# A change to a kernel

A Trainium2 kernel in Tile. Each change is traced through the code before it is run; then its result is given, and at the end why.

## The inputs

From the reference program:

~~~python
D_MODEL = 1024
BATCH = 1
SEQ = 512
DEPTH = 2
DEC_BATCH = 1
DEC_SEQ = 64
PAST_LEN = 256
CHUNK = 64
N_META = 16
RMS_EPS = 1e-6
N_HEADS = 8
HEAD_DIM = 64
ATTN_WIDTH = N_HEADS * HEAD_DIM
ROT_DIM = HEAD_DIM // 4
ROPE_THETA = 500000.0
IDX_HEADS = 4
IDX_DIM = 64
TOPK_MAX = 256
QBLOCK = 128
PAD_CHUNK = 2 ** 30
LRU_WIDTH = 512
LRU_BLOCKS = 8
LRU_BLOCK_DIM = LRU_WIDTH // LRU_BLOCKS
CONV_WIDTH = 4
LRU_C = 8.0
POOL_WIDTH = 512
POOL_WINDOWS = (2, 4, 8, 16)
POOL_GROUPS = 4
POOL_GROUP_DIM = POOL_WIDTH // POOL_GROUPS
POOL_HIST = 15
N_BRANCH = 3
BRANCH_WIDTH = 512
COL_SIZES = (ATTN_WIDTH, ATTN_WIDTH, ATTN_WIDTH, ATTN_WIDTH, IDX_HEADS * IDX_DIM, IDX_DIM, IDX_HEADS,
             LRU_WIDTH, LRU_WIDTH, POOL_WIDTH, POOL_WIDTH, N_BRANCH * D_MODEL)
N_IN = 4 * ATTN_WIDTH + IDX_HEADS * IDX_DIM + IDX_DIM + IDX_HEADS + 2 * LRU_WIDTH + 2 * POOL_WIDTH + N_BRANCH * D_MODEL
kernel_name = 'hybrid_dsa_rglru_pool_stream_step'
~~~

The reference program's inputs, by name, type and shape:

~~~text
x_prompt: float32 [1, 512, 1024]
x_sample: float32 [1, 64, 1024]
cache_k: float32 [2, 1, 256, 8, 64]
cache_v: float32 [2, 1, 256, 8, 64]
cache_kidx: float32 [2, 1, 256, 64]
state_conv: float32 [2, 1, 3, 512]
state_lru: float32 [2, 1, 512]
state_pool: float32 [2, 1, 15, 512]
meta_tokens: float32 [16, 1024]
norm_g: float32 [2, 1024]
w_in: float32 [2, 1024, 7492]
conv_w: float32 [2, 4, 512]
conv_b: float32 [2, 512]
lru_wa: float32 [2, 8, 64, 64]
lru_ba: float32 [2, 512]
lru_wx: float32 [2, 8, 64, 64]
lru_bx: float32 [2, 512]
lru_lambda: float32 [2, 512]
pool_w: float32 [2, 4, 128, 128]
pool_scale: float32 [2, 512]
w_branch_out: float32 [2, 3, 512, 1024]
w_out: float32 [2, 1024, 1024]
final_norm_g: float32 [1024]
~~~

## The kernel

This version passes the check below. Parts that the changes do not touch are left out, as marked.

~~~python
from contextlib import ExitStack
import numpy as np
import concourse.bacc as bacc
import concourse.bass as bass
import concourse.tile as tile
from concourse import mybir
from concourse.bass_utils import run_bass_kernel_spmd
F32 = mybir.dt.float32
F32R = mybir.dt.float32r
BF16 = mybir.dt.bfloat16
AF = mybir.ActivationFunctionType
ALU = mybir.AluOpType
L = 2
D = 1024
NM = 16
SEQ = 512
NP = NM + SEQ
NS = 64
NT = NP + NS
PAST = 256
NH = 8
EPS = 1e-6
MASKED = -3.0e38
TAKEN = -3.3e38
SWAP = [i ^ 8 if i < 16 else i for i in range(32)]
TILES = [(0, 128), (128, 128), (256, 128), (384, 128), (512, 80)]
NPRM = 112
O_CW, O_CB, O_BA, O_BX, O_LAM, O_PS, O_H0, O_CS, O_PH = 0, 16, 20, 24, 28, 32, 36, 40, 52
LOOK_DMA = 6
LOOK_SPLIT = 3
NRAW = 3
NSPL = 3
RATE_LRU = 0.4
RATE_ATT = 0.53
RATE_EARLY = 0.2
def dve(cols, ops):
    return cols / 0.96 + 150 * ops
class Side:
    def __init__(self, rate):
        self.rate = rate
        self.queues = []
        self.credit = 0.0
    def add(self, gen):
        self.queues.append(gen)
    def spend(self, ns):
        self.credit = self.credit + ns * self.rate if self.queues else 0.0
        while self.credit > 0 and self.queues:
            self.step()
    def step(self):
        try:
            self.credit -= next(self.queues[0])
        except StopIteration:
            self.queues.pop(0)
    def drain(self):
        while self.queues:
            self.step()
def build(ctx, tc, ap):
    nc = tc.nc
    pool = lambda name, bufs, **kw: ctx.enter_context(tc.tile_pool(name=name, bufs=bufs, **kw))
    const = pool("const", 1)
    lay = pool("lay", 1)
    xp = pool("xp", 1)
    big = pool("big", 3)
    yp = pool("yp", 1)
    wraw = pool("wraw", NRAW)
    wspl = pool("wspl", NSPL)
    tmp = pool("tmp", 1)
    ep = pool("ep", 3)
    sm = pool("sm", 6)
    lp = pool("lp", 2)
    psa = pool("psa", 3, space=bass.MemoryType.PSUM)
    psq = pool("psq", 2, space=bass.MemoryType.PSUM)
# ... lines 73 to 75 left out
    ident = const.tile([128, 128], F32)
    ones = const.tile([1, 128], F32)
    nc.gpsimd.memset(ones, 1.0)
    rope_c = const.tile([128, NT], F32)
    rope_s = const.tile([128, NT], F32)
    rcnt = const.tile([128, 4, 15], F32)
    prm = const.tile([128, L, NPRM], F32)
    mhalf = const.tile([128, 1], F32)
    nc.gpsimd.memset(mhalf, -0.5)
    vrem = const.tile([128, 4, 4, 128], F32)
    qiz = const.tile([128, 4, 128], F32)
    nc.gpsimd.memset(qiz, 0.0)
    hb = const.tile([128, L, 8], F32)
    psh = const.tile([128, L, 4], F32)
    sp = const.tile([128, 2, L, 4], F32)
    def setup_params():
        nc.vector.tensor_scalar(hb, prm[:, :, O_BA:O_BA + 8], 0.5, None, op0=ALU.mult)
        nc.vector.tensor_scalar(psh, prm[:, :, O_PS:O_PS + 4], 0.5, None, op0=ALU.mult)
        lam = prm[:, :, O_LAM:O_LAM + 4]
        t = [const.tile([128, L, 4], F32, name=f"spt{i}") for i in range(6)]
        nc.vector.scalar_tensor_tensor(t[0], lam, -1.0, lam, op0=ALU.mult, op1=ALU.max)
        nc.scalar.activation(t[1], t[0], AF.Exp, scale=-1.0)
        nc.vector.tensor_scalar(t[2], t[1], 2.0, None, op0=ALU.add)
        nc.vector.reciprocal(t[2], t[2])
        nc.vector.tensor_mul(t[2], t[2], t[1])
        nc.vector.tensor_mul(t[3], t[2], t[2])
        nc.vector.tensor_scalar(t[4], t[3], 1.0 / 17, 1.0 / 15, op0=ALU.mult, op1=ALU.add)
        for n in (13, 11, 9, 7, 5, 3, 1):
            nc.vector.tensor_mul(t[4], t[4], t[3])
            nc.vector.tensor_scalar(t[4], t[4], 1.0 / n, None, op0=ALU.add)
        nc.vector.scalar_tensor_tensor(t[4], t[4], 2.0, t[2], op0=ALU.mult, op1=ALU.mult)
        nc.vector.tensor_scalar(t[5], lam, -1.0, 0.0, op0=ALU.mult, op1=ALU.max)
        nc.vector.tensor_add(t[4], t[4], t[5])
        nc.vector.tensor_scalar(sp[:, 0], t[4], 4.0, None, op0=ALU.mult)
        nc.vector.tensor_scalar(sp[:, 1], t[4], -4.0, None, op0=ALU.mult)
    side = Side(RATE_ATT)
    side_lru = Side(RATE_LRU)
    def spend(ns):
        side_lru.spend(ns)
        side.spend(ns)
    slots = []
    for l in range(L):
        def tchunk(src, ks):
            out = []
            for a, b in ks:
                out.append((src[:, a:b, :], (b - a) * src.shape[2]))
            return out
        s_v = [tchunk(ap["wv"][l], [(0, 4), (4, 8)]), tchunk(ap["wvk"][l], [(0, 3), (3, 6), (6, 8)])]
        s_c = [[(ap["wc"][l, i], 1024)] for i in range(54)]
        s_b = [[[(ap["wb"][l, b, i], 1024)] for i in range(4)] for b in range(3)]
        s_o = [tchunk(ap["wo"][l, i], [(0, 4), (4, 8)]) for i in range(4)]
        slots.append(dict(v=s_v, c=s_c, b=s_b, o=s_o))
    C_QI, C_K, C_Q, C_XB, C_GB, C_XC, C_GC, C_GA, C_GM = 0, 2, 6, 10, 14, 18, 22, 26, 30
# ... lines 129 to 152 left out
    def prefetch(i):
        while done[0] < min(i + LOOK_DMA, len(flat)):
            n = done[0]
            src, size = flat[n]
            r = wraw.tile([128, 1024], F32, name="wr")
# ... lines 158 to 163 left out
        while done[1] < min(i + LOOK_SPLIT, len(flat)):
            n = done[1]
            r, size = w_raw.pop(n), flat[n][1]
            h = wspl.tile([128, 1024], F32R, name="wh")
            lo = wspl.tile([128, 1024], F32R, name="wl")
# ... lines 169 to 172 left out
    def take(ch):
        i = first[id(ch)]
        prefetch(i + len(ch) - 1)
        return [(w_hi.pop(i + n), w_lo.pop(i + n), ch[n][1]) for n in range(len(ch))]
    XTAG = ["lpa", "lpa", "pt", "sc", "rel", "lxc", "lthr", "lthi", "la", "lT"]
    XPOOL = [lp, lp] + [tmp] * 8
    def x_tiles(pre):
        t = []
        for i in range(5):
            t.append([XPOOL[2 * i + h].tile([128, 512], F32, tag=XTAG[2 * i + h], name=f"x{pre}{i}{h}",
                                             **(dict(bufs=4) if i == 0 else {}))
                      for h in range(2)])
        return t
    x1 = dram.tile([NT, D], F32, name="x1")
    gb_t = {}
    def load_g(i):
        g = lay.tile([128, D], F32, name="gB", tag="gb")
        src = ap["gall"]
        nc.sync.dma_start(g, src[i:i + 1, :].broadcast_to([128, D]))
        gb_t[i] = g
    def sumsq(x, rows, ss, col, a, b):
        h = a // 512
        junk = psq.tile([128, 512], F32, name="junk", tag="qk")
        nc.scalar.activation(junk[:rows, :b - a], x[h][:rows, a - 512 * h:b - 512 * h], AF.Square,
                             accum_out=ss[:rows, col:col + 1])
    def rstd_of(ss, n, rows):
        r = sm.tile([128, 2], F32, name="rstd")
        nc.vector.tensor_scalar(r[:rows, 0:1], ss[:rows, 0:1], 1.0 / D, EPS, op0=ALU.mult, op1=ALU.add)
        for i in range(1, n):
            nc.vector.scalar_tensor_tensor(r[:rows, 0:1], ss[:rows, i:i + 1], 1.0 / D, r[:rows, 0:1],
                                           op0=ALU.mult, op1=ALU.add)
        nc.gpsimd.tensor_tensor(r[:rows, 1:2], r[:rows, 0:1], mhalf[:rows], op=ALU.pow)
        return r[:rows, 1:2]
    def norm_T(x, rows, col, rstd, g, xh, xl):
        for h in range(2):
            xs = ep.tile([128, 512], F32, name="xs", tag="e")
            nc.vector.scalar_tensor_tensor(xs[:rows], x[h][:rows], rstd, g[h][:rows], op0=ALU.mult, op1=ALU.mult)
            p = psm.tile([128, 4, 128], F32, name="pT", tag="ms")
            for k in range(4):
                nc.tensor.transpose(p[:, k, :rows], xs[:rows, k * 128:k * 128 + 128], ident[:rows, :rows])
            dh = xh[:, 4 * h:4 * h + 4, col:col + rows]
            nc.scalar.activation(dh, p[:, :, :rows], AF.Copy)
            nc.vector.tensor_sub(xl[:, 4 * h:4 * h + 4, col:col + rows], p[:, :, :rows], dh.bitcast(F32))
    def new_xn():
        return (xp.tile([128, 8, NT], F32R, name="xh"), xp.tile([128, 8, NT], F32R, name="xl"))
    def mm3(out, pairs):
        n = len(pairs)
        for i, (a, b) in enumerate(pairs):
            nc.tensor.matmul(out, lhsT=a, rhs=b, start=(i == 0), stop=(i == n - 1))
    def t_project(ch, cols, src, evac, tiles=TILES):
        w = take(ch)
        sh, sl = src
        for t, (c0, rows) in enumerate(tiles):
            p = psa.tile([128, 512], F32, name="acc", tag="acc")
            pairs, late = [], []
            k = 0
            for hi, lo, size in w:
                for kk in range(size // cols):
                    wh, wl = hi[:, kk * cols:(kk + 1) * cols], lo[:, kk * cols:(kk + 1) * cols]
                    a, b = sh[:, k, c0:c0 + rows], sl[:, k, c0:c0 + rows]
                    pairs += [(a, wh), (b, wh)]
                    late.append((a, wl))
                    k += 1
            mm3(p[:rows, :cols], pairs + late)
            evac(t, c0, rows, p)
            spend(24 * max(cols, 256) / 2.4)
    def c_project(ch, nk, src, pieces, evac, w=None, off=0, stride=128):
        if w is None:
            w = take(ch)
        hi, lo, _ = w[0]
        sh, sl = src
        for i, (c0, n) in enumerate(pieces):
            p = psa.tile([128, 512], F32, name="acc", tag="acc")
            pairs = []
            for k in range(nk):
                wh = hi[:, k * stride + off:k * stride + off + 128]
                wl = lo[:, k * stride + off:k * stride + off + 128]
                a, b = sh[:, k, c0:c0 + n], sl[:, k, c0:c0 + n]
                pairs += [(wh, a), (wh, b), (wl, a)]
            mm3(p[:, :n], pairs)
            evac(i, c0, n, p[:, :n])
            spend(3 * nk * n / 2.4)
    FULL = [(0, 296), (296, 296)]
    def layer(l, xn, x_src, last):
        xh, xl = xn
        s = slots[l]
        C0 = NM if last else 0
        half = (NT - C0) // 2
        PIECES = [(C0, half), (C0 + half, half)]
        NC = NT - C0
        QK_ = big.tile([128, 8 * NT + 256], F32, name="QK", tag="big")
        QK = QK_[:, :8 * NT].rearrange("p (t c) -> p t c", t=8)
        VE = 5 * 512 + 3 * NT
        VI = big.tile([128, VE + 768], F32, name="VI", tag="big")
        V = VI[:, :2560].rearrange("p (t c) -> p t c", t=5)
        QI = VI[:, 2560:VE].rearrange("p (t c) -> p t c", t=3)
        qz = [QK_[:, 8 * NT:].rearrange("p (t c) -> p t c", t=2),
              VI[:, VE:VE + 256].rearrange("p (t c) -> p t c", t=2)]
        qzs = VI[:, VE + 256:].rearrange("p (t c) -> p t c", t=4)
        CH = big.tile([128, 5208], F32, name="CH", tag="big")
        kc = CH[:, 0:1024].rearrange("p (t c) -> p t c", t=4)
        cv = CH[:, 1024:2048].rearrange("p (t c) -> p t c", t=2)
        kx = CH[:, 2048:2304]
        vs = CH[:, 2304:2816]
        XB = CH[:, 2816:2816 + 4 * 598].rearrange("p (g c) -> p g c", g=4)
        prl = prm[:, l]
        bd = lay.tile([128, 2, 4, 128], F32, name="bd", tag="gb")
        pw = lay.tile([128, 4, 128], F32, name="pw")
        def late_loads():
            if l == 0:
                nc.sync.dma_start(rope_s, ap["rope"][1])
                nc.sync.dma_start(rope_c, ap["rope"][0])
                nc.sync.dma_start(prm, ap["prm"])
                nc.sync.dma_start(rcnt, ap["rcnt"])
                setup_params()
                nc.gpsimd.memset(vrem, 0.0)
            nc.sync.dma_start(kx, ap["cxT"][l])
            nc.gpsimd.memset(bd, 0.0)
            nc.sync.dma_start(bd[0:64, :, :, 0:64], ap["lruw"][l, 0:64])
            nc.sync.dma_start(bd[64:128, :, :, 64:128], ap["lruw"][l, 64:128])
            nc.sync.dma_start(kc, ap["ckT"][l])
            nc.sync.dma_start(cv, ap["cv"][l])
            nc.sync.dma_start(pw, ap["poolw"][l])
            nc.gpsimd.memset(qz[0], 0.0)
            nc.gpsimd.memset(VI[:, VE:], 0.0)
            nc.gpsimd.memset(vs[64:128], 0.0)
            nc.gpsimd.memset(XB[:, :, 0:3], 0.0)
            nc.gpsimd.tensor_copy(XB[:, :, 531:534], prl[:, O_CS:O_CS + 12].rearrange("p (g c) -> p g c", g=4))
        wq = lay.tile([128, 5, 4], F32, name="wq")
        wqn = lay.tile([128, 4], F32, name="wqn")
        def rope(x, c0):
            r = x.shape[0]
            t = ep.tile([128, NT], F32, name="rt", tag="e")
            nc.vector.stream_shuffle(t[:r, c0:], x[:, c0:], SWAP)
            nc.gpsimd.tensor_tensor(t[:r, c0:], t[:r, c0:], rope_s[:r, c0:], op=ALU.mult)
            nc.gpsimd.tensor_tensor(x[:, c0:], x[:, c0:], rope_c[:r, c0:], op=ALU.mult)
            nc.vector.tensor_tensor(x[:, c0:], x[:, c0:], t[:r, c0:], op=ALU.add)
        def rotated(ch, dst, pieces):
            def ev(i, c0, n, p):
                nc.scalar.activation(dst[:, c0:c0 + n], p, AF.Copy)
            c_project(ch, 8, xn, pieces, ev)
            rope(dst, pieces[0][0])
        def indexer_keys():
            wt = ep.tile([4, NT], F32, name="wt", tag="e")
            wd = sm.tile([4, 128], F32, name="wd", bufs=1)
            def ev(t, c0, rows, p):
                ev_v(1)(t, c0, rows, p)
                st = sm.tile([128, 68], F32, name="kst", bufs=2)
                nc.scalar.activation(st[:rows], p[:rows, 256:324], AF.Copy)
                q = psm.tile([128, 4, 128], F32, name="pT", tag="ms")
                nc.tensor.transpose(q[:68, 0, :rows], st[:rows], ident[:rows, :rows])
                nc.scalar.activation(QI[0:64, 2, c0:c0 + rows], q[0:64, 0, :rows], AF.Copy)
                nc.scalar.activation(wt[:, c0:c0 + rows], q[64:68, 0, :rows], AF.Copy)
            t_project(s["v"][1], 324, xn, ev)
            rope(QI[0:64, 2], 0)
            nc.vector.tensor_copy(QI[64:128, 2], QI[0:64, 2])
            nc.sync.dma_start(ap["kx"][l], QI[0:64, 2])
            nc.gpsimd.tensor_copy(wd[:, 0:64], wt[:, NP:])
            nc.gpsimd.tensor_copy(wd[:, 64:128], wt[:, NP:])
            p = psm.tile([128, 4, 128], F32, name="pT", tag="ms")
            pw_ = p[:, 0, 0:20].rearrange("p (j h) -> p j h", j=5)
            for j in range(5):
                src = wd if j == 4 else wt[:, NM + 128 * j:NM + 128 * j + 128]
                nc.tensor.transpose(pw_[:, j], src, ident[0:4, 0:4])
            nc.scalar.activation(wq, pw_, AF.Copy)
            nc.scalar.activation(wqn, pw_[:, 0], AF.Copy, scale=-1.0)
        def out_rows(dst_p, dst_s, c0, rows, src):
            n = min(rows, NP - c0)
            nc.sync.dma_start(dst_p[c0:c0 + n], src[:n])
            if n < rows:
                nc.sync.dma_start(dst_s, src[n:rows])
        def ev_v(half_i):
            def f(t, c0, rows, p):
                a = slice(half_i * 256, half_i * 256 + 256)
                nc.scalar.activation(V[:rows, t, a], p[:rows, :256], AF.Copy)
                out_rows(ap["v_p"][l][:, a], ap["v_s"][l][:, a], c0, rows, V[:, t, a])
                if t == 4:
                    nc.sync.dma_start(vs[0:64, a], V[16:80, 4, a])
            return f
        bias = {}
        def kspan(j):
            w = NM + 128 * (j + 1)
            if w <= 512:
                return [(0, w)]
            return [(0, w // 2), (w // 2, w // 2)]
        def index(j):
            sample = j == 4
            rows = 128
            q0 = NP if sample else NM + 128 * j
            w = 320 if sample else NM + 128 * (j + 1)
            sc = tmp.tile([128, 528], F32, name="sc", tag="sc")
# ... lines 364 to 369 left out
            for h in range(4):
                q = qiz[:, h]
                for a, n in spans:
                    p = psq.tile([128, 512], F32, name="pq", tag="qk")
# ... lines 374 to 381 left out
                    else:
                        r = tmp.tile([128, 400], F32, name="rel", tag="rel")
# ... lines 384 to 387 left out
            if j == 0:
                lo = slice(64, 128)
                back = sc[lo, w - 1::-1]
                m8 = sm.tile([128, 8], F32, name="m8", bufs=2)
# ... lines 392 to 395 left out
                b = lp.tile([128, 528], BF16, name="bias", tag="bias")
# ... lines 397 to 401 left out
                return
            if not sample:
                nc.gpsimd.memset(sc[0:64, w - 64:w], MASKED)
            m8 = sm.tile([128, 8], F32, name="m8", bufs=2)
            for _ in range(10 if sample else 16):
                nc.vector.max(m8, sc[:, :w])
                nc.vector.match_replace(sc[:, :w], m8, sc[:, :w], TAKEN)
                yield dve(2 * w, 2) + 90
            b = lp.tile([128, 528], BF16, name="bias", tag="bias")
# ... lines 411 to 413 left out
        def attend(j):
            sample = j == 4
            q0 = NP if sample else NM + 128 * j
            nq = 64 if sample else 128
            w = 320 if sample else NM + 128 * (j + 1)
            wm = w if sample else w - 16
            spans = [(0, 320)] if sample else kspan(j)
            b = bias.pop(j)
            nb = 3 if sample else j + 1
            if sample:
                for o in (0, 64):
                    nc.gpsimd.tensor_copy(qzs[o:o + 64, :, o:o + 64], QK[o:o + 64, 0:4, NP:NT])
            else:
                prem = lp.tile([128, NH, 16], F32, name="prem", tag="prem")
            pvs = {}
            P = {}
            def val(i, u):
                c = slice(u * 128, u * 128 + 128)
                if sample:
                    return cv[:, i, c] if i < 2 else vs[:, c]
                return V[:, i, c]
            def logits(units):
                T, M = {}, {}
                if not sample:
                    i = units[0] // 2
                    for o in (0, 64):
                        nc.gpsimd.tensor_copy(qz[i % 2][o:o + 64, o // 64], QK[o:o + 64, i, q0:q0 + 128])
                for u in units:
                    T[u] = lp.tile([128, 528], F32, name="lpa", tag="lpa", bufs=4)
                    M[u] = sm.tile([128, 4], F32, name="mn")
                for i, (a, n) in enumerate(spans):
                    ps = {}
                    for u in units:
                        p = ps[u] = psq.tile([128, 512], F32, name="pq", tag="qk")
                        if sample:
                            nc.tensor.matmul(p[:, 0:256], lhsT=qzs[:, u], rhs=kc[:, u, :], start=True, stop=True)
                            nc.tensor.matmul(p[:, 256:320], lhsT=qzs[:, u], rhs=QK[:, 4 + u, NP:NT],
                                             start=True, stop=True)
                        else:
                            nc.tensor.matmul(p[:, :n], lhsT=qz[u // 2 % 2][:, u % 2], rhs=QK[:, 4 + u // 2, a:a + n],
                                             start=True, stop=True)
                    for u in units:
                        t, mn = T[u], M[u]
                        nc.vector.tensor_tensor_reduce(t[:, a:a + n], ps[u][:, :n], b[:, a:a + n], -0.125,
                                                       3.0e38 if i == 0 else mn[:, i - 1:i], ALU.add, ALU.min,
                                                       mn[:, i:i + 1])
                i = len(spans) - 1
                for u in units:
                    t, mn = T[u], M[u]
                    nc.scalar.activation(t[:, :w], t[:, :w], AF.Exp, bias=mn[:, i:i + 1], scale=-1.0,
                                         accum_out=mn[:, 2:3])
                    nc.vector.reciprocal(mn[:, 3:4], mn[:, 2:3])
                    nc.gpsimd.tensor_scalar(t[:, :wm], t[:, :wm], mn[:, 3:4], None, op0=ALU.mult)
                    if sample:
                        nc.gpsimd.memset(t[:, w:384], 0.0)
                    else:
                        nc.gpsimd.tensor_scalar(prem[:, u], t[:, wm:w], mn[:, 3:4], None, op0=ALU.mult)
                    P[u] = t
            def values(units):
                i = units[0] if sample else units[0] // 2
                pt = tmp.tile([128, 4, 2, 128], F32, name="pt", tag="pt")
                for n, u in enumerate(units):
                    t = P.pop(u)
                    ps = psm.tile([128, 4, 128], F32, name="pT", tag="ms")
                    for k in range(nb):
                        nc.tensor.transpose(ps[:, k], t[:, 128 * k:128 * k + 128], ident)
                    if u % 2:
                        nc.vector.tensor_copy(pt[:, :nb, n], ps[:, :nb])
                    else:
                        nc.scalar.activation(pt[:, :nb, n], ps[:, :nb], AF.Copy)
                if sample:
                    if i == 0:
                        pvs[0] = psv.tile([128, 4, 128], F32, name="pv", tag="pv")
                    for k in range(nb):
                        nc.tensor.matmul(pvs[0][:, i], lhsT=val(k, i), rhs=pt[:, k, 0], start=(k == 0),
                                         stop=(k == nb - 1))
                    return
                if i % 2 == 0:
                    pvs[i // 2] = psv.tile([128, 2, 2, 128], F32, name="pv", tag="pv")
                for k in range(nb):
                    nc.tensor.matmul(pvs[i // 2][:, i % 2], lhsT=val(k, i), rhs=pt[:, k],
                                     start=(k == 0 and i % 2 == 0), stop=(k == nb - 1), skip_group_check=True)
            def half(a):
                for n in range(2):
                    o = 64 * n
                    nc.scalar.activation(QK[o:o + 64, 2 * a:2 * a + 2, q0:q0 + 128], pvs[a][o:o + 64, :, n], AF.Copy)
            def rest():
                ps = psm.tile([128, 4, 128], F32, name="pT", tag="ms")
                nc.tensor.transpose(ps[:, 0], prem.rearrange("p h c -> p (h c)"), ident)
                pr = tmp.tile([128, 128], F32, name="pr", tag="pr")
                nc.scalar.activation(pr, ps[:, 0], AF.Copy)
                p = psm.tile([128, 4, 128], F32, name="pT", tag="ms")
                for i in range(4):
                    nc.tensor.matmul(p[:, i], lhsT=vrem[:, j, i], rhs=pr, start=True, stop=True)
                a = QK[:, 0:4, q0:q0 + 128]
                nc.vector.tensor_tensor(a, p, a, op=ALU.add)
            groups = [[u] for u in range(4)] if sample else [[2 * u, 2 * u + 1] for u in range(4)]
            for i in range(5):
                if i < 4:
                    logits(groups[i])
                    yield len(groups[i]) * (dve(w, len(spans)) + 160)
                if i > 0:
                    values(groups[i - 1])
                    if not sample and i % 2 == 0:
                        half(i // 2 - 1)
                    yield dve(128 * nb, 1)
            if sample:
                for o in (0, 64):
                    nc.scalar.activation(QK[o:o + 64, 0:4, NP:NT], pvs[0][o:o + 64, :, o:o + 64], AF.Copy)
            else:
                rest()
            yield 300
        def attend_meta():
            n = NM
            mx = sm.tile([128, 3, NH], F32, name="mx", bufs=1)
            lm = sm.tile([128, NH, NM], F32, name="lm", bufs=1)
            bc = lambda a, m: a.rearrange("p (h o) -> p h o", o=1).to_broadcast([n, m, n])
            for s in range(2):
                p = psq.tile([128, 512], F32, name="pq", tag="qk")
                pr = p[:n, :4 * n].rearrange("p (h c) -> p h c", h=4)
                o = 64 * s
                for h in range(4):
                    nc.tensor.matmul(pr[:, h], lhsT=QK[o:o + 64, h, :n], rhs=QK[o:o + 64, 4 + h, :n],
                                     start=True, stop=True)
                nc.vector.tensor_reduce(mx[:n, 0, 4 * s:4 * s + 4], pr, axis=mybir.AxisListType.X, op=ALU.max)
                nc.vector.tensor_tensor(lm[:n, 4 * s:4 * s + 4], pr, bc(mx[:n, 0, 4 * s:4 * s + 4], 4),
                                        op=ALU.subtract)
            yield 1700
            nc.scalar.activation(lm[:n], lm[:n], AF.Exp, scale=0.125)
            nc.vector.tensor_reduce(mx[:n, 1], lm[:n], axis=mybir.AxisListType.X, op=ALU.add)
            nc.vector.reciprocal(mx[:n, 2], mx[:n, 1])
            nc.vector.tensor_tensor(lm[:n], lm[:n], bc(mx[:n, 2], NH), op=ALU.mult)
            yield 1000
            ps = psm.tile([128, 4, 128], F32, name="pT", tag="ms")
            pm = ps[:n, 0, :].rearrange("p (h c) -> p h c", h=NH)
            for h in range(NH):
                nc.tensor.transpose(pm[:, h], lm[:n, h], ident[:n, :n])
            lt = sm.tile([128, NH, NM], F32, name="lt", bufs=1)
            nc.vector.tensor_copy(lt[:n], pm)
            pv = psv.tile([128, 4, 128], F32, name="pv", tag="pv")
            for h in range(NH):
                o = 64 * (h % 2)
                nc.tensor.matmul(pv[o:o + 64, h // 2, :n], lhsT=V[:n, 0, h * 64:h * 64 + 64],
                                 rhs=lt[:n, 4 * (h % 2) + h // 2], start=True, stop=True)
            nc.scalar.activation(QK[:, 0:4, 0:n], pv[:, :, :n], AF.Copy)
            yield 2000
        stl = lay.tile([128, 4, 8], F32, name="stl")
        stp = lay.tile([128, 4, 30], F32, name="stp")
        def ev_pad(dst, pad):
            def f(i, c0, n, p):
                a = min(n, NP - c0)
                nc.scalar.activation(dst[:, pad + c0:pad + c0 + a], p[:, :a], AF.Copy)
                if a < n:
                    o = 2 * pad + c0 + a
                    nc.scalar.activation(dst[:, o:o + n - a], p[:, a:n], AF.Copy)
            return f
        def lru(g):
            xb = XB[:, g]
            n = 595
            xc = tmp.tile([128, 622], F32, name="lxc", tag="lxc")
            cw = lambda j: prl[:, O_CW + 4 * j + g:O_CW + 4 * j + g + 1]
            nc.vector.tensor_scalar(xc[:, :n], xb[:, 0:n], cw(0), prl[:, O_CB + g:O_CB + g + 1],
                                    op0=ALU.mult, op1=ALU.add)
            yield 400
            for j in range(1, 4):
                nc.vector.scalar_tensor_tensor(xc[:, :n], xb[:, j:j + n], cw(j), xc[:, :n],
                                               op0=ALU.mult, op1=ALU.add)
                yield 690
            nc.gpsimd.tensor_copy(stl[:, g, 0:3], xb[:, 528:531])
            nc.gpsimd.tensor_copy(stl[:, g, 4:7], xb[:, 595:598])
            th = []
            for w in range(2):
                t = tmp.tile([128, 622], F32, name=("lthr", "lthi")[w], tag=("lthr", "lthi")[w])
                for a, m in ((0, 298), (298, 297)):
                    p = psm.tile([128, 512], F32, name="pg", tag="ms")
                    nc.tensor.matmul(p[:, :m], lhsT=bd[:, w, g], rhs=xc[:, a:a + m], start=True, stop=True)
                    nc.scalar.activation(t[:, a:a + m], p[:, :m], AF.Tanh, scale=0.5,
                                         bias=hb[:, l, 4 * w + g:4 * w + g + 1])
                th.append(t[:, :n])
                yield 700
            tr, ti = th
            la = tmp.tile([128, 622], F32, name="la", tag="la")[:, :n]
            lT = tmp.tile([128, 622], F32, name="lT", tag="lT")[:, :n]
            s4, n4 = sp[:, 0, l, g:g + 1], sp[:, 1, l, g:g + 1]
            nc.scalar.activation(la, tr, AF.Exp, scale=n4, bias=n4)
            nc.scalar.activation(lT, tr, AF.Tanh, scale=s4, bias=s4)
            nc.scalar.activation(tr, la, AF.Square)
            nc.vector.scalar_tensor_tensor(ti, ti, 1.0, xc[:, :n], op0=ALU.add, op1=ALU.mult)
            nc.vector.scalar_tensor_tensor(lT, tr, 1.0, lT, op0=ALU.add, op1=ALU.mult)
            yield 1400
            nc.scalar.activation(lT, lT, AF.Sqrt)
            nc.vector.scalar_tensor_tensor(lT, lT, 0.5, ti, op0=ALU.mult, op1=ALU.mult)
            yield 700
            nc.vector.tensor_tensor_scan(xb[:, 0:NP], la[:, 0:NP], lT[:, 0:NP], 0.0, ALU.mult, ALU.add)
            nc.vector.tensor_tensor_scan(xb[:, 531:595], la[:, 531:595], lT[:, 531:595],
                                         prl[:, O_H0 + g:O_H0 + g + 1], ALU.mult, ALU.add)
            nc.gpsimd.tensor_copy(stl[:, g, 3:4], xb[:, 527:528])
            nc.gpsimd.tensor_copy(stl[:, g, 7:8], xb[:, 594:595])
            yield 1300
            if g == 3:
                nc.sync.dma_start(ap["st_l"][l], stl)
        def last_values():
            for h in range(NH):
                c = 64 * (h % 2)
                nc.sync.dma_start(vrem[16 * h:16 * h + 16, :, h // 2, c:c + 64], V[0:16, 1:5, h * 64:h * 64 + 64])
        def new_y():
            return (yp.tile([128, 4, NT], F32R, name="yh"), yp.tile([128, 4, NT], F32R, name="yl"))
        def gate(ch):
            e = ep.tile([128, NT], F32, name="e", tag="e")
            def ev(i, c0, n, p):
                nc.scalar.activation(e[:, c0:c0 + n], p, AF.Tanh, scale=0.5)
                nc.vector.scalar_tensor_tensor(e[:, c0:c0 + n], e[:, c0:c0 + n], 1.0, p, op0=ALU.add, op1=ALU.mult)
            c_project(ch, 8, (xh, xl), PIECES, ev)
            return e
        def split_y(y, g, e):
            yh, yl = y
            nc.scalar.activation(yh[:, g, C0:], e[:, C0:], AF.Copy)
            nc.vector.tensor_sub(yl[:, g, C0:], e[:, C0:], yh[:, g, C0:].bitcast(F32))
        state = {}
        def mix(b, n, y):
            if n == 0:
                state["m"] = big.tile([128, 8, NT], F32, name="m", tag="big")
            if n == 2:
                state["mh"] = big.tile([128, 8, NT], F32R, name="mh", tag="big")
                state["ml"] = big.tile([128, 8, NT], F32R, name="ml", tag="big")
            m = state["m"]
            for i in range(4):
                es = []
                for j in (2 * i, 2 * i + 1):
                    e = ep.tile([128, NT], F32, name="e", tag="e")
                    def ev(_, c0, nn, p, e=e):
                        nc.scalar.activation(e[:, c0:c0 + nn], p, AF.Tanh, scale=0.5)
                    c_project(s["c"][C_GM + 8 * b + j], 8, (xh, xl), PIECES, ev)
                    es.append(e)
                w = take(s["b"][b][i])
                for jj in range(2):
                    j, e = 2 * i + jj, es[jj]
                    dst = m[:, j] if n == 0 else e
                    def ev(_, c0, nn, p, e=e, dst=dst):
                        nc.vector.scalar_tensor_tensor(dst[:, c0:c0 + nn], e[:, c0:c0 + nn], 1.0, p,
                                                       op0=ALU.add, op1=ALU.mult)
                    c_project(None, 4, y, PIECES, ev, w=w, off=128 * jj, stride=256)
                    if n == 1:
                        nc.gpsimd.tensor_tensor(m[:, j, C0:], m[:, j, C0:], e[:, C0:], op=ALU.add)
                    if n == 2:
                        nc.gpsimd.tensor_tensor(e[:, C0:], m[:, j, C0:], e[:, C0:], op=ALU.add)
                        mh, ml = state["mh"], state["ml"]
                        nc.scalar.activation(mh[:, j, C0:], e[:, C0:], AF.Copy, scale=0.5)
                        nc.vector.scalar_tensor_tensor(ml[:, j, C0:], e[:, C0:], 0.5, mh[:, j, C0:].bitcast(F32),
                                                       op0=ALU.mult, op1=ALU.subtract)
        def pool_group(g, xq, e, y):
# ... lines 665 to 667 left out
            for i in range(g + 1):
                d = 1 << i
                nxt = tmp.tile([128, 622], F32, name=tags[i % 2], tag=tags[i % 2])
                nc.vector.tensor_add(nxt[:, lo + d:622], cur[:, lo + d:622], cur[:, lo:622 - d])
                cur, lo = nxt, lo + d
            pl = tmp.tile([128, 622], F32, name="lthr", tag="lthr")
            nc.vector.scalar_tensor_tensor(pl[:, w - 1:NP], cur[:, 15 + w - 1:15 + NP], 1.0 / w,
                                           xq[:, 15 + w - 1:15 + NP], op0=ALU.mult, op1=ALU.subtract)
            nc.vector.scalar_tensor_tensor(pl[:, NP:NT], cur[:, 558:622], 1.0 / w, xq[:, 558:622],
                                           op0=ALU.mult, op1=ALU.subtract)
            nc.vector.tensor_mul(pl[:, 0:w - 1], cur[:, 15:15 + w - 1], rcnt[:, g, 0:w - 1])
# ... lines 679 to 681 left out
            for c0, n in PIECES:
                p = psm.tile([128, 512], F32, name="pg", tag="ms")
                nc.tensor.matmul(p[:, :n], lhsT=pw[:, g], rhs=pl[:, c0:c0 + n], start=True, stop=True)
                nc.vector.scalar_tensor_tensor(e[:, c0:c0 + n], p[:, :n], psh[:, l, g:g + 1], e[:, c0:c0 + n],
                                               op0=ALU.mult, op1=ALU.mult)
            split_y(y, g, e)
            if g == 3:
                nc.sync.dma_start(ap["st_p"][l], stp)
        t_project(s["v"][0], 256, xn, ev_v(0))
        late_loads()
        indexer_keys()
        last_values()
        for i in range(2):
            rotated(s["c"][C_QI + i], QI[:, i], FULL)
        side.rate = RATE_EARLY
        side.add(index(4))
        side.add(index(0))
        side.add(index(1))
        for g in range(4):
            c_project(s["c"][C_XB + g], 8, xn, FULL, ev_pad(XB[:, g], 3))
            side_lru.add(lru(g))
        for i in range(4):
            rotated(s["c"][C_K + i], QK[:, 4 + i], FULL)
        nc.sync.dma_start(ap["kT"][l], QK[:, 4:8])
        for i in range(4):
            rotated(s["c"][C_Q + i], QK[:, i], PIECES)
        side_lru.drain()
        side.rate = RATE_ATT
        if not last:
            side.add(attend_meta())
        side.add(attend(4))
        side.add(attend(0))
# ... lines 714 to 719 left out
        for g in range(4):
            e = gate(s["c"][C_GB + g])
            hg = XB[:, g]
            nc.vector.scalar_tensor_tensor(e[:, C0:NP], hg[:, C0:NP], 0.5, e[:, C0:NP], op0=ALU.mult, op1=ALU.mult)
            nc.vector.scalar_tensor_tensor(e[:, NP:NT], hg[:, 531:595], 0.5, e[:, NP:NT], op0=ALU.mult, op1=ALU.mult)
            split_y(y, g, e)
        mix(1, 0, y)
        y = new_y()
        for g in range(4):
            xq = tmp.tile([128, 622], F32, name="lxc", tag="lxc")
            nc.gpsimd.memset(xq[:, 0:15], 0.0)
            nc.gpsimd.tensor_copy(xq[:, 543:558], prl[:, O_PH + 15 * g:O_PH + 15 * g + 15])
            c_project(s["c"][C_XC + g], 8, xn, FULL, ev_pad(xq, 15))
            e = gate(s["c"][C_GC + g])
            pool_group(g, xq, e, y)
        mix(2, 1, y)
        side.drain()
        y = new_y()
        for g in range(4):
            e = gate(s["c"][C_GA + g])
            nc.vector.scalar_tensor_tensor(QK[:, g, C0:], QK[:, g, C0:], 0.5, e[:, C0:], op0=ALU.mult, op1=ALU.mult)
            split_y(y, g, QK[:, g])
        otiles = [(C0 + 128 * i, 128) for i in range(4)] + [(C0 + 512, NT - C0 - 512)]
        x = x_tiles("o")
        for t, (c0, rows) in enumerate(otiles):
            for h in range(2):
                nc.sync.dma_start(x[t][h][:rows], x_src[c0:c0 + rows, h * 512:h * 512 + 512])
        mix(0, 2, y)
        load_g(l + 1)
        g = gb_t[l + 1]
        ss = [sm.tile([128, 3], F32, name=f"ss{t}", bufs=1) for t in range(5)]
        nxt = None if last else new_xn()
        def ev_out(c):
            def f(t, c0, rows, p):
# ... lines 754 to 762 left out
                if c == 3:
                    r = rstd_of(ss[t], 3, rows)
                    if not last:
                        for h in range(2):
                            nc.sync.dma_start(x1[c0:c0 + rows, h * 512:h * 512 + 512], x[t][h][:rows])
                        norm_T(x[t], rows, c0, r, (g[:, 0:512], g[:, 512:1024]), *nxt)
                    else:
                        dst = ap["y_p"][128 * t:128 * t + rows] if t < 4 else ap["y_s"]
                        a, b = x[t][0][:rows], x[t][1][:rows]
                        nc.vector.scalar_tensor_tensor(b, b, r, g[:rows, 512:1024], op0=ALU.mult, op1=ALU.mult)
                        nc.sync.dma_start(dst[:, 512:1024], b)
                        nc.scalar.activation(a, a, AF.Copy, scale=r)
                        nc.sync.dma_start(dst[:, 0:512], a)
            return f
        for c in range(4):
# ... lines 778 to 781 left out
    def load_x(t):
        c0, rows = TILES[t]
        for h in range(2):
            nc.sync.dma_start(x[t][h][:rows], ap["xin"][c0:c0 + rows, h * 512:h * 512 + 512])
    load_x(0)
    g0 = gb_t[0] = lay.tile([128, D], F32, name="gB", tag="gb")
# ... lines 788 to 793 left out
    def warm(n):
        for _ in range(n):
            p = psa.tile([128, 512], F32, name="warm", tag="acc")
            nc.tensor.matmul(p[:, 0:256], lhsT=qiz[:, 0], rhs=qiz[:, 0:2], start=True, stop=True)
    warm(2)
    gp = []
    for h in range(2):
        p = psa.tile([128, 512], F32, name="gp", tag="acc")
# ... lines 802 to 804 left out
    for t, (c0, rows) in enumerate(TILES):
        ss = sm.tile([128, 3], F32, name=f"ss{t}", bufs=1)
# ... lines 807 to 839 left out
    def cols(lo, n, size):
        return w[..., lo:lo + n * size].reshape(L, 128, 8, n, size).transpose(0, 3, 1, 2, 4)
# ... lines 842 to 861 left out
OUTS = dict(y_p=(SEQ, D), y_s=(NS, D), v_p=(L, NP, 512), v_s=(L, NS, 512), kT=(L, 128, 4, NT), kx=(L, 64, NT),
            st_l=(L, 128, 4, 8), st_p=(L, 128, 4, 30))
def kernel(**inputs):
# ... lines 865 to 867 left out
    for k, v in arrays.items():
        ap[k] = nc.dram_tensor(k, v.shape, mybir.dt.from_np(v.dtype), kind="ExternalInput").ap()
    for k, s in OUTS.items():
        ap[k] = nc.dram_tensor(k, s, F32, kind="ExternalOutput").ap()
# ... lines 872 to 880 left out
    st = o["st_p"].transpose(0, 3, 2, 1).reshape(L, 1, 30, 512)
# ... lines 882 to 885 left out
~~~

## The check

Each version is built for the chip and then run in the instruction-level simulator with its race detector on. The run must end, and the outputs must be finite and agree with the reference within bounds. A version can fail by a data race, a semaphore race, a deadlock, NaN or inf, wrong values, a read of memory that it has not written, or a refusal by the build. The simulator fills memory that was never written with NaN and refuses most reads of bytes that still belong to an earlier tile. Tile gives a tile its slot at its first write; tiles of one tag take their slots in the order in which the code first writes them, while other ready work may be reordered; a deadlock over slots is found when the kernel is built.

## Change 1, to the kernel above

~~~diff
--- before.py
+++ after.py
@@ -28,7 +28,7 @@
 O_CW, O_CB, O_BA, O_BX, O_LAM, O_PS, O_H0, O_CS, O_PH = 0, 16, 20, 24, 28, 32, 36, 40, 52
 LOOK_DMA = 6
 LOOK_SPLIT = 3
-NRAW = 3
+NRAW = 2
 NSPL = 3
 RATE_LRU = 0.4
 RATE_ATT = 0.53
@@ -82,7 +82,6 @@
     prm = const.tile([128, L, NPRM], F32)
     mhalf = const.tile([128, 1], F32)
     nc.gpsimd.memset(mhalf, -0.5)
-    vrem = const.tile([128, 4, 4, 128], F32)
     qiz = const.tile([128, 4, 128], F32)
     nc.gpsimd.memset(qiz, 0.0)
     hb = const.tile([128, L, 8], F32)
@@ -260,20 +259,21 @@
         half = (NT - C0) // 2
         PIECES = [(C0, half), (C0 + half, half)]
         NC = NT - C0
-        QK_ = big.tile([128, 8 * NT + 256], F32, name="QK", tag="big")
-        QK = QK_[:, :8 * NT].rearrange("p (t c) -> p t c", t=8)
+        Q = lay.tile([128, 4, NT], F32, name="Q")
+        KB = big.tile([128, 8 * NT + 4 * (NM + NS)], F32, name="KS", tag="big")
+        KS = KB[:, :8 * NT].bitcast(F32R).rearrange("p (t c) -> p t c", t=8)
+        KR = KB[:, 8 * NT:].rearrange("p (t c) -> p t c", t=4)
         VE = 5 * 512 + 3 * NT
-        VI = big.tile([128, VE + 768], F32, name="VI", tag="big")
+        VI = big.tile([128, VE + 512], F32, name="VI", tag="big")
         V = VI[:, :2560].rearrange("p (t c) -> p t c", t=5)
         QI = VI[:, 2560:VE].rearrange("p (t c) -> p t c", t=3)
-        qz = [QK_[:, 8 * NT:].rearrange("p (t c) -> p t c", t=2),
-              VI[:, VE:VE + 256].rearrange("p (t c) -> p t c", t=2)]
-        qzs = VI[:, VE + 256:].rearrange("p (t c) -> p t c", t=4)
+        qzs = VI[:, VE:].rearrange("p (t c) -> p t c", t=4)
         CH = big.tile([128, 5208], F32, name="CH", tag="big")
         kc = CH[:, 0:1024].rearrange("p (t c) -> p t c", t=4)
         cv = CH[:, 1024:2048].rearrange("p (t c) -> p t c", t=2)
         kx = CH[:, 2048:2304]
         vs = CH[:, 2304:2816]
+        vrem = CH[:, 0:2048].rearrange("p (j i c) -> p j i c", j=4, i=4)
         XB = CH[:, 2816:2816 + 4 * 598].rearrange("p (g c) -> p g c", g=4)
         prl = prm[:, l]
         bd = lay.tile([128, 2, 4, 128], F32, name="bd", tag="gb")
@@ -285,7 +285,6 @@
                 nc.sync.dma_start(prm, ap["prm"])
                 nc.sync.dma_start(rcnt, ap["rcnt"])
                 setup_params()
-                nc.gpsimd.memset(vrem, 0.0)
             nc.sync.dma_start(kx, ap["cxT"][l])
             nc.gpsimd.memset(bd, 0.0)
             nc.sync.dma_start(bd[0:64, :, :, 0:64], ap["lruw"][l, 0:64])
@@ -293,7 +292,6 @@
             nc.sync.dma_start(kc, ap["ckT"][l])
             nc.sync.dma_start(cv, ap["cv"][l])
             nc.sync.dma_start(pw, ap["poolw"][l])
-            nc.gpsimd.memset(qz[0], 0.0)
             nc.gpsimd.memset(VI[:, VE:], 0.0)
             nc.gpsimd.memset(vs[64:128], 0.0)
             nc.gpsimd.memset(XB[:, :, 0:3], 0.0)
@@ -312,6 +310,17 @@
                 nc.scalar.activation(dst[:, c0:c0 + n], p, AF.Copy)
             c_project(ch, 8, xn, pieces, ev)
             rope(dst, pieces[0][0])
+        def keys(i):
+            r = ep.tile([128, NT], F32, name="kr", tag="e")
+            rotated(s["c"][C_K + i], r, FULL)
+            nc.sync.dma_start(ap["kT"][l][:, i], r)
+            nc.gpsimd.tensor_copy(KR[:, i, 0:NM], r[:, 0:NM])
+            nc.gpsimd.tensor_copy(KR[:, i, NM:], r[:, NP:NT])
+            for n in range(2):
+                o, z = 64 * n, 64 - 64 * n
+                hi = KS[o:o + 64, 2 * i + n]
+                nc.scalar.activation(hi, r[o:o + 64], AF.Copy)
+                nc.vector.tensor_sub(KS[z:z + 64, 2 * i + n], r[o:o + 64], hi.bitcast(F32))
         def indexer_keys():
             wt = ep.tile([4, NT], F32, name="wt", tag="e")
             wd = sm.tile([4, 128], F32, name="wd", bufs=1)
@@ -422,10 +431,10 @@
             nb = 3 if sample else j + 1
             if sample:
                 for o in (0, 64):
-                    nc.gpsimd.tensor_copy(qzs[o:o + 64, :, o:o + 64], QK[o:o + 64, 0:4, NP:NT])
+                    nc.gpsimd.tensor_copy(qzs[o:o + 64, :, o:o + 64], Q[o:o + 64, :, NP:NT])
             else:
                 prem = lp.tile([128, NH, 16], F32, name="prem", tag="prem")
-            pvs = {}
+            pvs, qds = {}, {}
             P = {}
             def val(i, u):
                 c = slice(u * 128, u * 128 + 128)
@@ -434,10 +443,16 @@
                 return V[:, i, c]
             def logits(units):
                 T, M = {}, {}
-                if not sample:
-                    i = units[0] // 2
-                    for o in (0, 64):
-                        nc.gpsimd.tensor_copy(qz[i % 2][o:o + 64, o // 64], QK[o:o + 64, i, q0:q0 + 128])
+                if not sample and units[0] % 4 == 0:
+                    qd = qds[0] = tmp.tile([128, 2, 2, 2, 128], F32R, name="qd", tag="qd")
+                    for n in range(2):
+                        o, z = 64 * n, 64 - 64 * n
+                        q = Q[o:o + 64, units[0] // 2:units[0] // 2 + 2, q0:q0 + 128]
+                        hi = qd[o:o + 64, n, 0]
+                        nc.scalar.activation(hi, q, AF.Copy)
+                        nc.vector.tensor_sub(qd[o:o + 64, n, 1], q, hi.bitcast(F32))
+                        nc.scalar.activation(qd[z:z + 64, n, 0], q, AF.Copy)
+                        nc.vector.tensor_sub(qd[z:z + 64, n, 1], q, hi.bitcast(F32))
                 for u in units:
                     T[u] = lp.tile([128, 528], F32, name="lpa", tag="lpa", bufs=4)
                     M[u] = sm.tile([128, 4], F32, name="mn")
@@ -447,11 +462,12 @@
                         p = ps[u] = psq.tile([128, 512], F32, name="pq", tag="qk")
                         if sample:
                             nc.tensor.matmul(p[:, 0:256], lhsT=qzs[:, u], rhs=kc[:, u, :], start=True, stop=True)
-                            nc.tensor.matmul(p[:, 256:320], lhsT=qzs[:, u], rhs=QK[:, 4 + u, NP:NT],
+                            nc.tensor.matmul(p[:, 256:320], lhsT=qzs[:, u], rhs=KR[:, u, NM:],
                                              start=True, stop=True)
                         else:
-                            nc.tensor.matmul(p[:, :n], lhsT=qz[u // 2 % 2][:, u % 2], rhs=QK[:, 4 + u // 2, a:a + n],
-                                             start=True, stop=True)
+                            for k in range(2):
+                                nc.tensor.matmul(p[:, :n], lhsT=qds[0][:, u % 2, k, u // 2 % 2], rhs=KS[:, u, a:a + n],
+                                                 start=(k == 0), stop=(k == 1))
                     for u in units:
                         t, mn = T[u], M[u]
                         nc.vector.tensor_tensor_reduce(t[:, a:a + n], ps[u][:, :n], b[:, a:a + n], -0.125,
@@ -496,16 +512,16 @@
             def half(a):
                 for n in range(2):
                     o = 64 * n
-                    nc.scalar.activation(QK[o:o + 64, 2 * a:2 * a + 2, q0:q0 + 128], pvs[a][o:o + 64, :, n], AF.Copy)
+                    nc.scalar.activation(Q[o:o + 64, 2 * a:2 * a + 2, q0:q0 + 128], pvs[a][o:o + 64, :, n], AF.Copy)
             def rest():
                 ps = psm.tile([128, 4, 128], F32, name="pT", tag="ms")
                 nc.tensor.transpose(ps[:, 0], prem.rearrange("p h c -> p (h c)"), ident)
-                pr = tmp.tile([128, 128], F32, name="pr", tag="pr")
+                pr = tmp.tile([128, 128], F32, name="pr", tag="rel")
                 nc.scalar.activation(pr, ps[:, 0], AF.Copy)
                 p = psm.tile([128, 4, 128], F32, name="pT", tag="ms")
                 for i in range(4):
                     nc.tensor.matmul(p[:, i], lhsT=vrem[:, j, i], rhs=pr, start=True, stop=True)
-                a = QK[:, 0:4, q0:q0 + 128]
+                a = Q[:, :, q0:q0 + 128]
                 nc.vector.tensor_tensor(a, p, a, op=ALU.add)
             groups = [[u] for u in range(4)] if sample else [[2 * u, 2 * u + 1] for u in range(4)]
             for i in range(5):
@@ -519,7 +535,8 @@
                     yield dve(128 * nb, 1)
             if sample:
                 for o in (0, 64):
-                    nc.scalar.activation(QK[o:o + 64, 0:4, NP:NT], pvs[0][o:o + 64, :, o:o + 64], AF.Copy)
+                    nc.scalar.activation(Q[o:o + 64, :, NP:NT], pvs[0][o:o + 64, :, o:o + 64], AF.Copy)
+                last_values()
             else:
                 rest()
             yield 300
@@ -533,7 +550,7 @@
                 pr = p[:n, :4 * n].rearrange("p (h c) -> p h c", h=4)
                 o = 64 * s
                 for h in range(4):
-                    nc.tensor.matmul(pr[:, h], lhsT=QK[o:o + 64, h, :n], rhs=QK[o:o + 64, 4 + h, :n],
+                    nc.tensor.matmul(pr[:, h], lhsT=Q[o:o + 64, h, :n], rhs=KR[o:o + 64, h, :n],
                                      start=True, stop=True)
                 nc.vector.tensor_reduce(mx[:n, 0, 4 * s:4 * s + 4], pr, axis=mybir.AxisListType.X, op=ALU.max)
                 nc.vector.tensor_tensor(lm[:n, 4 * s:4 * s + 4], pr, bc(mx[:n, 0, 4 * s:4 * s + 4], 4),
@@ -555,7 +572,7 @@
                 o = 64 * (h % 2)
                 nc.tensor.matmul(pv[o:o + 64, h // 2, :n], lhsT=V[:n, 0, h * 64:h * 64 + 64],
                                  rhs=lt[:n, 4 * (h % 2) + h // 2], start=True, stop=True)
-            nc.scalar.activation(QK[:, 0:4, 0:n], pv[:, :, :n], AF.Copy)
+            nc.scalar.activation(Q[:, :, 0:n], pv[:, :, :n], AF.Copy)
             yield 2000
         stl = lay.tile([128, 4, 8], F32, name="stl")
         stp = lay.tile([128, 4, 30], F32, name="stp")
@@ -613,6 +630,7 @@
             if g == 3:
                 nc.sync.dma_start(ap["st_l"][l], stl)
         def last_values():
+            nc.gpsimd.memset(vrem, 0.0)
             for h in range(NH):
                 c = 64 * (h % 2)
                 nc.sync.dma_start(vrem[16 * h:16 * h + 16, :, h // 2, c:c + 64], V[0:16, 1:5, h * 64:h * 64 + 64])
@@ -690,7 +708,6 @@
         t_project(s["v"][0], 256, xn, ev_v(0))
         late_loads()
         indexer_keys()
-        last_values()
         for i in range(2):
             rotated(s["c"][C_QI + i], QI[:, i], FULL)
         side.rate = RATE_EARLY
@@ -701,10 +718,9 @@
             c_project(s["c"][C_XB + g], 8, xn, FULL, ev_pad(XB[:, g], 3))
             side_lru.add(lru(g))
         for i in range(4):
-            rotated(s["c"][C_K + i], QK[:, 4 + i], FULL)
-        nc.sync.dma_start(ap["kT"][l], QK[:, 4:8])
+            keys(i)
         for i in range(4):
-            rotated(s["c"][C_Q + i], QK[:, i], PIECES)
+            rotated(s["c"][C_Q + i], Q[:, i], PIECES)
         side_lru.drain()
         side.rate = RATE_ATT
         if not last:
@@ -737,8 +753,8 @@
         y = new_y()
         for g in range(4):
             e = gate(s["c"][C_GA + g])
-            nc.vector.scalar_tensor_tensor(QK[:, g, C0:], QK[:, g, C0:], 0.5, e[:, C0:], op0=ALU.mult, op1=ALU.mult)
-            split_y(y, g, QK[:, g])
+            nc.vector.scalar_tensor_tensor(Q[:, g, C0:], Q[:, g, C0:], 0.5, e[:, C0:], op0=ALU.mult, op1=ALU.mult)
+            split_y(y, g, Q[:, g])
         otiles = [(C0 + 128 * i, 128) for i in range(4)] + [(C0 + 512, NT - C0 - 512)]
         x = x_tiles("o")
         for t, (c0, rows) in enumerate(otiles):
~~~

### Trace

1. Hunks, in the diff's order.
 - `NRAW` goes from 3 to 2, so tag `wr` has two slots.
 - The const `vrem` (8192 B) goes away.
 - `Q` is a new `lay` tile, 4*592*4 = 9472 B.
 - `KB` replaces `QK_` in tag `big`, with views `KS` (F32R, 8x592) and `KR` (4x80).
 - `VI` shrinks and `qz` goes.
 - `vrem` becomes the view `CH[:, 0:2048]`, on top of `kc` and `cv`.
 - The `vrem` and `qz[0]` memsets leave `late_loads`.
 - `keys(i)` is new and takes an `ep` tile of tag `e`.
 - `logits` builds `qd` (tmp, 4096 B) and issues two F32R matmuls.
 - `pr` moves to tag `rel`.
 - `last_values()` moves to the end of `attend(4)` and now clears `vrem`.
 - Readers of `QK` become readers of `Q`, `KR`, `KS` or the `ep` tile of `keys`.

2. Space. The change is -4096 (wr) -8192 (vrem) +9472 (Q) +4096 (qd) -512 (pr) = +768 B. Tag `big` keeps its maximum, since `CH` has 5208 columns, `KB` 4736+320 = 5056 and `VI` 4336+512 = 4848. The printed tiles add up to about 224,000 B with the change and about 223,300 B before it. The earlier figure already exceeds about 208 KiB and passes, so the scratch reserve must be set in unseen lines of `kernel`. Against the 229,376 B of a partition the new sum fits. Whether 768 B more fits the builder's real limit stays open, as a small risk.

3. `NRAW = 2` with `LOOK_DMA = 6`: can the raw tiles lock? By `prefetch(1)`, which the first `take` calls, DMAs 0 to 6 and splits 0 to 3 are traced. DMA 2 needs split 0, and DMA 6 needs split 4, which is traced at the next prefetch. Split 3 needs raw 3 and the `wh` slot of chunk 0, freed by chunk 0's matmuls. Every edge leads to a smaller index, and `t_project` with three chunks needs only three `wh` slots. The inside of `prefetch` is partly left out. The chain has no cycle, only less look-ahead.

4. Arithmetic of `keys` and `qd`. For n = 0, `KS[0:64, 2i]` holds hi and `KS[64:128, 2i]` holds r - hi. For n = 1 the halves swap. `qd[:, n, 0]` holds q hi on both halves, and `qd[:, n, 1]` holds q - hi on both. With k = 0 the matmul gives qhi·(khi+klo), with k = 1 qlo·(khi+klo). The sum is the full product of 64 channels, and both matmuls share a start/stop pair in one bank. For u = 3 the slice is `qd[:, 1, k, 1]` against `KS[:, 3]`, which is pair 1, head half 1. For units 4 to 7 `qd` is rebuilt from `Q[.., 2:4, ..]`. The indices hold.

5. Legality. `tensor_sub(KS[z:z+64, ...], r[o:o+64], hi)` has both inputs starting at o and only the output elsewhere, so the Trainium skill's page on VectorE (two inputs in different quadrants) is not touched. The bitcast writes F32R through its own view. The widths 144, 272, 400 and 264 fit one bank.

6. Does `half` spoil a query not yet split? `half(0)` runs at i = 2 and writes `Q[:, 0:2]`, after `logits(groups[2])` has read pairs 2 and 3. `half(1)` writes pairs 2 and 3 at i = 4. Nothing unread is overwritten.

7. `KR`: `r[:, 0:NM]` gives 16 columns and `r[:, NP:NT]` gives 64. `attend(4)` reads `KR[:, u, NM:]`, and `attend_meta` reads `:n`. Both are written in `keys`. In the last layer `Q` is written from column 16, and its reads start at 16.

8. `vrem` over `kc` and `cv`. `last_values()` runs after all of `attend(4)` has been traced, so the memset follows the last reads of `kc[:, u, :]` and `cv[:, i, c]` within the same tile. Columns 0:2048 stop before `kx` and `vs`. `attend(0)` is queued behind `attend(4)`, so its `rest()` reads filled bytes. The contents are sound.

9. The lifetime of `CH` has changed. Tag `big` has 3 slots: KS, VI and CH. The fourth tile is `state["m"]`, made in `mix(1, 0, y)` and first written by `ev` with `dst = m[:, j]`. Which slot can it take? Before the change `CH` was last used by `attend(4)`, by the indexer and by `hg = XB[:, g]` of the GB gates. Now `matmul(p[:, i], lhsT=vrem[:, j, i], ...)` in `rest()` reads `CH` for j = 0 to 3. `VI` (through `val`) and `KB` (through `KS`) are also held until `attend(3)`. So `m` must wait for `attend(3)` whichever slot it gets.

10. Where does `attend(3)` stand in the code? Between `side.rate = RATE_ATT` and the mix the printed spends are four gates of 3*8*592/2.4 = 5920 ns, 23.7 us at 0.53, about 12.5 us of credit. Meta is 4.7 us and `attend(4)` about 5.1, which nearly uses it up. Still to come are attends 0 to 3 (about 5.1, 6.7, 8.3 and 11.1 us) and the indexes 2 and 3 (16 rounds of about 1223 and 1490 ns, 43 us and more). Apart from the one for `attend(0)`, the lines adding them are left out, but the early part adds only 4, 0 and 1. `mix(1, 0)` spends 8*5920 + 8*2960 = 71 us, 37.6 us of credit. By the first `pool_group` about 56 us are spent against roughly 85 or more, so `attend(3)` is traced after it; `side.drain()` after `mix(2, 1, y)` fits this.

11. Later placement alone is no deadlock, since ready work may be reordered. Does anything tie `attend(3)` behind the write of `m`? In `mix(1, 0)` the first `ev` for jj = 0, pieces 0 and 1, and the third for jj = 1, which writes `m[:, 1]`, each hold an `acc` tile, and `psa` has 3. The fourth `acc` tile cannot be written. All later `acc` tiles follow in tag order, including `c_project(s["c"][C_XC + g], ...)` that fills `xq`. `pool_group` needs `xq` to make `pl`, then writes `pg` with tag `ms` in `psm`. The transposes in `values` and `rest` of `attend(3)` use tag `ms` too, and are first written after that `pg`.

12. The cycle: m waits for the release of CH, VI or KB; that waits for `attend(3)`; its `pT` waits its turn behind `pg`; `pg` waits for `xq`; `xq` waits for `acc`; `acc` waits for the evacuation into m. The old code escaped because `attend(4)` and its `ms` tiles come before any `pg`.

13. Weighing. Values, operands and initial writes trace clean. The slot cycle does not depend on timing and is found when the kernel is built. The only earlier rival is the space limit, with growth of 768 B. The forecast is a deadlock over slots of tag `big` against `acc` and `ms`.

Verdict before the run: it deadlocks (chance of passing: 10 in 100).

### Result

The version deadlocked.

~~~text
DeadlockException: Deadlock detected!
Tile pw_6897 (needed by I-7057, InstDMACopy from kernel.py::294) is waiting for a slot of tag 'pw' (without tag= or offset=, a tile's tag is its name) of pool 'lay' (bufs=1); all of that tag's slots are held by pw_316.
Tile bd_6896 (needed by I-7052, InstMemset from kernel.py::289) is waiting for a slot of tag 'gb' of pool 'lay' (bufs=1); all of that tag's slots are held by gB_6160.
Tile lxc_3385 (needed by I-3386, InstMemset from kernel.py::746) is waiting for a slot of tag 'lxc' (without tag= or offset=, a tile's tag is its name) of pool 'tmp' (bufs=1); all of that tag's slots are held by lxc_3205.
Tile wh_2382 (needed by I-2384, InstActivation from kernel.py::168) is waiting for a slot of tag 'wh' (without tag= or offset=, a tile's tag is its name) of pool 'wspl' (bufs=3); all of that tag's slots are held by wh_2147, wh_2212, wh_2278.
Tile m_2143 (needed by I-2295, InstTensorScalarPtr from kernel.py::671) is waiting for a slot of tag 'big' of pool 'big' (bufs=3); all of that tag's slots are held by CH_314, KS_312, VI_313.
Tile wr_2276 (needed by I-2277, InstDMACopy from kernel.py::160) is waiting for a slot of tag 'wr' (without tag= or offset=, a tile's tag is its name) of pool 'wraw' (bufs=2); all of that tag's slots are held by wr_2145, wr_2210.
Tile acc_2344 (needed by I-2345, InstMatmult from kernel.py::220) is waiting for a slot of tag 'acc' (without tag= or offset=, a tile's tag is its name) of pool 'psa' (bufs=3); all of that tag's slots are held by acc_2282, acc_2312, acc_2326.
Tile qd_4343 (needed by I-4344, InstActivation from kernel.py::452) is waiting for a slot of tag 'qd' (without tag= or offset=, a tile's tag is its name) of pool 'tmp' (bufs=1); all of that tag's slots are held by qd_3479.
Tile pq_3559 (needed by I-3560, InstMatmult from kernel.py::469) is waiting for a slot of tag 'qk' of pool 'psq' (bufs=2); all of that tag's slots are held by pq_3492, pq_3495.
[cut]
~~~

## Trying a fix

Steps 9 to 12 found this: `m_2143` waits while CH_314, KS_312 and VI_313 hold `big`, and acc_2344 waits behind it. CH must end with `attend(4)`, so compact `vrem` goes over `qzs` in VI, and `pr` separates the head pairs. The message is cut.

~~~diff
--- before.py
+++ after.py
@@ -274,5 +274,5 @@
         kx = CH[:, 2048:2304]
         vs = CH[:, 2304:2816]
-        vrem = CH[:, 0:2048].rearrange("p (j i c) -> p j i c", j=4, i=4)
+        vrem = VI[:, VE:].rearrange("p (j c) -> p j c", j=4)
         XB = CH[:, 2816:2816 + 4 * 598].rearrange("p (g c) -> p g c", g=4)
         prl = prm[:, l]
@@ -517,9 +517,11 @@
                 ps = psm.tile([128, 4, 128], F32, name="pT", tag="ms")
                 nc.tensor.transpose(ps[:, 0], prem.rearrange("p h c -> p (h c)"), ident)
-                pr = tmp.tile([128, 128], F32, name="pr", tag="rel")
-                nc.scalar.activation(pr, ps[:, 0], AF.Copy)
+                pr = tmp.tile([128, 4, 128], F32, name="pr", tag="rel")
+                nc.gpsimd.memset(pr, 0.0)
+                for i in range(4):
+                    nc.scalar.activation(pr[32 * i:32 * i + 32, i], ps[32 * i:32 * i + 32, 0], AF.Copy)
                 p = psm.tile([128, 4, 128], F32, name="pT", tag="ms")
                 for i in range(4):
-                    nc.tensor.matmul(p[:, i], lhsT=vrem[:, j, i], rhs=pr, start=True, stop=True)
+                    nc.tensor.matmul(p[:, i], lhsT=vrem[:, j], rhs=pr[:, i], start=True, stop=True)
                 a = Q[:, :, q0:q0 + 128]
                 nc.vector.tensor_tensor(a, p, a, op=ALU.add)
@@ -634,5 +636,5 @@
             for h in range(NH):
                 c = 64 * (h % 2)
-                nc.sync.dma_start(vrem[16 * h:16 * h + 16, :, h // 2, c:c + 64], V[0:16, 1:5, h * 64:h * 64 + 64])
+                nc.sync.dma_start(vrem[16 * h:16 * h + 16, :, c:c + 64], V[0:16, 1:5, h * 64:h * 64 + 64])
         def new_y():
             return (yp.tile([128, 4, NT], F32R, name="yh"), yp.tile([128, 4, NT], F32R, name="yl"))
~~~

CH again has no reader in `attend(0)` to `attend(3)`, so `m` can take its slot. The new `vrem` fills exactly the 512 columns of `qzs`, dead after `attend(4)`; VI already lives that long. `pr` has 512 columns, which tag `rel` already has through `x_tiles`. No space is added. Zero blocks keep the products equal. What remains is the 768 B of step 2 or a second fault hidden by the deadlock. Chance of passing: 77 in 100.

The patched version was refused by the build.

~~~text
DOES NOT COMPILE: [INTERNAL_ERROR] [NCC_INLA001] Unhandled exception with message: === BIR verification failed ===
Reason: Instruction output is consumed by FP32r matmult I-2622 but is not rounded to FP32r
Instruction: I-1225
Opcode: TensorCopy
Instruction Source: (TensorCopy: I-1225)Source Kernel "kernel:"File "kernel.py",line 317
Output index: 0
Argument AP:
Access Pattern: [[5056,128],[1,16]]
Offset: 4736
Memory Location: {KS_312}@SB<0,85568>(128x20224)#Internal DebugInfo: <KS_312||[128, 5056]>
[cut]
~~~

### A second try, on top of the first

The first try's fault is gone: the build gets past the deadlock and shows a second one that it hid. The message, cut at its end, names I-1225, a TensorCopy into KS_312 at offset 4736 with 16 columns. 8*592 = 4736, so it is the copy of `r[:, 0:NM]` into `KR[:, 0, 0:NM]`. `KR` is a plain F32 view of `KB`, whose other view `KS` feeds the F32R matmuls of `logits`; the refusal counts an F32 write anywhere in that memory as their input. The change's `KB` line set it off. One repair is to keep `KR` out of that tile. `VI` lives as long and has room: 4336 + 512 + 320 = 5168 columns, below the 5208 of `CH`. `KS` becomes a native F32R tile, like `mh`.

~~~diff
--- before.py
+++ after.py
@@ -261,12 +261,11 @@
         NC = NT - C0
         Q = lay.tile([128, 4, NT], F32, name="Q")
-        KB = big.tile([128, 8 * NT + 4 * (NM + NS)], F32, name="KS", tag="big")
-        KS = KB[:, :8 * NT].bitcast(F32R).rearrange("p (t c) -> p t c", t=8)
-        KR = KB[:, 8 * NT:].rearrange("p (t c) -> p t c", t=4)
+        KS = big.tile([128, 8, NT], F32R, name="KS", tag="big")
         VE = 5 * 512 + 3 * NT
-        VI = big.tile([128, VE + 512], F32, name="VI", tag="big")
+        VI = big.tile([128, VE + 512 + 4 * (NM + NS)], F32, name="VI", tag="big")
         V = VI[:, :2560].rearrange("p (t c) -> p t c", t=5)
         QI = VI[:, 2560:VE].rearrange("p (t c) -> p t c", t=3)
-        qzs = VI[:, VE:].rearrange("p (t c) -> p t c", t=4)
+        qzs = VI[:, VE:VE + 512].rearrange("p (t c) -> p t c", t=4)
+        KR = VI[:, VE + 512:].rearrange("p (t c) -> p t c", t=4)
         CH = big.tile([128, 5208], F32, name="CH", tag="big")
         kc = CH[:, 0:1024].rearrange("p (t c) -> p t c", t=4)
@@ -274,5 +273,5 @@
         kx = CH[:, 2048:2304]
         vs = CH[:, 2304:2816]
-        vrem = VI[:, VE:].rearrange("p (j c) -> p j c", j=4)
+        vrem = VI[:, VE:VE + 512].rearrange("p (j c) -> p j c", j=4)
         XB = CH[:, 2816:2816 + 4 * 598].rearrange("p (g c) -> p g c", g=4)
         prl = prm[:, l]
~~~

Only the F32R copies and subtractions of `keys` now write `KS`. `VI` already took plain F32 writes through `V` and passed that test, so `KR` there should pass too. Tag `big` keeps its 5208 columns. The clearing of `VI[:, VE:]` now also covers `KR`, but it comes in `late_loads`, before `keys` fills it. The remaining risk is another refusal behind this one, or wrong values, since the run had not reached the simulator. Chance of passing: 80 in 100.

The patched version passed the check.

The pass confirms that moving `vrem` off CH ends the deadlock and that step 2's 768 B fit; no chip ran it. It cures both faults. The first try's "CH must end with `attend(4)`" leaves out `hg = XB[:, g]` in the GB gates, which reads CH as well. Moving `KR` and making `KS` a native F32R tile were not tested apart. Given up is `vrem` over `kc` and `cv`; `rest()` gains a memset and three more activations.

## Why change 1 failed

By the check's rule, tiles of one tag are first written in code order, and a full tag waits for a release. Before the change `vrem` was a const tile, so the last readers of CH were `attend(4)` and the GB gates.

The second rule is the build's: what an engine copies or computes into a tile for an F32R matmul must be written as F32R, and here an F32 write beside those columns in the same tile counted too. In the first kernel `QK` was plain F32 throughout.

On a chip. The build stops while the instructions are being ordered, so no program exists and nothing reaches a chip.

The trace in hindsight. The forecast was right, and steps 9 to 12 decided it. The credit holds: 12.5 plus 37.6 plus 6.3 us is about 56 us, against at least about 84 us of side work.

Step 10 is doubtful in "which nearly uses it up". Twelve projections of 5920 ns at `RATE_EARLY` give about 14.2 us of credit, but the rounds of `index(4)` and `index(1)` alone cost 10.6 plus 15.3 us. Unless a left-out line drains the queue, the remainder runs ahead of `attend_meta` and `attend(4)`, which then do not end within the GB gates. This puts `attend(3)` later, and `attend(4)` behind the first write of `m`.

Step 12 is false in "come before any `pg`": `lru` also makes `pg` tiles in tag `ms`, ahead of `attend(4)`. Within the layer only `pool_group`'s `pg` tiles come later. The link through `ms` stays likely, since no printed line of the message names that tag.

Step 13 is false in "operands and initial writes trace clean". The refusal over F32R stood behind the deadlock, and steps 5 and 7 passed over the F32 writes of `KR` beside `KS`.

Step 10 rested on left-out lines for where the later attends and indexes are queued. Step 2 guessed at the reserve set in `kernel`. Step 3 found no cycle from `NRAW = 2`, and the patched version passes with it.

To carry over. When a small buffer is moved into a view of a larger pooled tile, find the view's last reader in code order. Then check whether the next tile of that tag must be written before that reader can run, following the other tags (here `acc` and `ms`) that its write holds up. Check the dtypes too: keep what an engine copies or computes as plain F32 out of a tile that an F32R matmul reads.
